# A change to a kernel

A Trainium2 kernel in raw Bass. Each change is traced through the code before it is run; then its result is given, and at the end why.

## The inputs

From the reference program:

~~~python
D_MODEL = 1024
BATCH = 1
SEQ = 256
DEPTH = 1
DEC_BATCH = 1
DEC_SEQ = 1024
PAST_LEN = 256
GRID_W = 64
N_HEADS = 8
HEAD_DIM = 64
V_DIM = 2 * HEAD_DIM
ATTN_WIDTH = N_HEADS * V_DIM
D_HYENA = D_MODEL // 2
HYENA_ORDER = 2
FILTER_EMB = 33
FILTER_HIDDEN = 64
D_FF = 4 * D_MODEL
ROPE_THETA = 10000.0
EPS = 1e-6
Q_BLOCK = 128
DECAY_TARGET = 1e-2
FAST_DECAY_PCT = 0.3
SLOW_DECAY_PCT = 1.5
Q_COLS = N_HEADS * 2 * HEAD_DIM
K_COLS = N_HEADS * 2 * HEAD_DIM
V_COLS = N_HEADS * V_DIM
HY_COLS = 3 * D_HYENA
GATE_COLS = 2 * D_MODEL
IN_COLS = Q_COLS + K_COLS + V_COLS + HY_COLS + GATE_COLS
SPLITS = (Q_COLS, Q_COLS + K_COLS, Q_COLS + K_COLS + V_COLS, Q_COLS + K_COLS + V_COLS + HY_COLS)
kernel_name = "diff_hyena_prefix_dit_step"
~~~

The reference program's inputs, by name, type and shape:

~~~text
x_prompt: float32 [1, 256, 1024]
x_sample: float32 [1, 1024, 1024]
cache_k: float32 [1, 1, 256, 8, 2, 64]
cache_v: float32 [1, 1, 256, 8, 128]
c: float32 [1, 1024]
c_ctx: float32 [1024]
w_ada: float32 [1, 1024, 6144]
b_ada: float32 [1, 6144]
norm1_g: float32 [1, 1024]
norm2_g: float32 [1, 1024]
w_in: float32 [1, 1024, 6656]
lam_q1: float32 [1, 64]
lam_k1: float32 [1, 64]
lam_q2: float32 [1, 64]
lam_k2: float32 [1, 64]
attn_subln_g: float32 [1, 128]
conv_w: float32 [1, 3, 1536]
conv_b: float32 [1, 1536]
filt_w1: float32 [1, 33, 64]
filt_b1: float32 [1, 64]
filt_w2: float32 [1, 64, 64]
filt_b2: float32 [1, 64]
filt_w3: float32 [1, 64, 2048]
filt_freq: float32 [1, 64]
hy_bias: float32 [1, 2, 512]
w_br_attn: float32 [1, 1024, 1024]
w_br_hy: float32 [1, 512, 1024]
w_out: float32 [1, 1024, 1024]
w_up: float32 [1, 1024, 4096]
w_down: float32 [1, 4096, 1024]
final_g: float32 [1024]
~~~

## The kernel

This version passes the check below. Parts that the changes do not touch are left out, as marked.

~~~python
from contextlib import ExitStack, contextmanager
import math
import numpy as np
import concourse.bass as bass
from concourse import mybir
F32 = mybir.dt.float32
F32R = mybir.dt.float32r
ALU = mybir.AluOpType
ACT = mybir.ActivationFunctionType
AX = mybir.AxisListType
P = 128
D = 1024
KD = D // P
CTX, LAT, PAST = 256, 1024, 256
T = CTX + LAT
# ... lines 16 to 20 left out
HEADS, HD, VD = 8, 64, 128
CH = 512
# ... lines 23 to 27 left out
Q_U, K_U, U_U, G_U = 8, 8, 12, 16
# ... lines 29 to 33 left out
class Room:
    def __init__(self, nc, name, ctx):
        self.nc, self.name, self.ctx, self.sems = nc, name, ctx, []
    def sb(self, name, shape, dt=F32):
        return self.ctx.enter_context(self.nc.sbuf_tensor(f"{self.name}_{name}", shape, dt))
    def bank(self, name):
        return self.ctx.enter_context(self.nc.psum_tensor(f"{self.name}_{name}", [P, 512], F32))
    def place(self):
        return (self.nc.sbuf_base + 31) // 32 * 32
    def over(self, name, offset, shape, dt=F32):
        return self.nc.alloc_sbuf_tensor_at(f"{self.name}_{name}", shape, dt, offset=offset)
    def sem(self, name):
        self.sems.append(self.nc.alloc_semaphore(name=f"{self.name}_{name}"))
        return self.sems[-1]
# ... lines 48 to 61 left out
def products(pe, out, w_hi, w_lo, x_hi, x_lo, first, last):
    pe.matmul(out, w_hi, x_hi, start=first, stop=False)
    pe.matmul(out, w_hi, x_lo, start=False, stop=False)
    return pe.matmul(out, w_lo, x_hi, start=False, stop=last)
N_QK = Q_U + K_U
QUARTERS = 4
NB = D // 512
CTX_Q, LAT_Q = CTX // P, LAT // P
UNITS = CTX_Q + LAT_Q
KEYS = CTX + PAST + LAT
KEY_LAT = CTX + PAST
# ... lines 73 to 98 stand in the diff
        (hi_done, lo_done, out_mm, quarter, evac, tables_in, cache_in, new_k_out, prep, rotated, part_h, part_l,
         part_out, cond_in, sigm, silu, ada_dot, fin) = (st.sem(n) for n in (
            "hi_done", "lo_done", "out_mm", "quarter", "evac", "tables_in", "cache_in", "new_k_out", "prep", "rotated",
            "part_h", "part_l", "part_out", "cond_in", "sigm", "silu", "ada_dot", "fin"))
        block = st.block()
        def width(n):
            return KEYS if n % 2 else T
        def v_uses(s, x):
            return sum(1 + (V_ORDER[y][1] < CTX_Q) for y in range(s, x, 4))
        def latent(n):
            return slice(KEY_LAT if n % 2 else CTX, width(n))
# ... lines 110 to 117 stand in the diff
                if n >= 2:
                    sp.wait_ge(ada_dot, 2 * n - 2)
                sp.dma_start(wa[n % 2][:], g.d["w_adaT"][n]).then_inc(wa_in[n % 2], 16)
            def store_parts(n):
                sp.wait_ge(part_l, n + 1)
# ... lines 123 to 139 stand in the diff
                    store_parts(n - 2)
                if n % 2:
# ... lines 142 to 149 left out
                if n % 2:
                    sp.dma_start(g.new_k[n // 2], qk[1][:, 0:CTX]).then_inc(new_k_out, 16)
# ... lines 152 to 154 left out
            for n in (N_QK - 2, N_QK - 1):
                store_parts(n)
            load(N_QK + 5)
            late = iter(range(sum(ADA_AT), WITH_ADA))
# ... lines 159 to 164 stand in the diff
                sp.wait_ge(evac, QK_O + x + 1)
                cols = slice(n * 512, (n + 1) * 512)
                dst = g.v[t, :, cols]
                sp.dma_start(dst, vo[x % 4][:]).then_inc(v_stored[x % 4], 16)
                if t < CTX_Q:
                    sp.dma_start(g.new_v[t, :, cols], vo[x % 4][:]).then_inc(v_stored[x % 4], 16)
            for s in range(4):
                sp.wait_ge(v_stored[s], 16 * v_uses(s, len(V_ORDER)))
            sp.wait_ge(part_out, 32 * N_QK)
            sp.wait_ge(new_k_out, 16 * K_U)
# ... lines 175 to 181 stand in the diff
                    act.wait_ge(out_mm, QK_O + TT)
                elif j >= N_QK + QUARTERS:
                    act.wait_ge(quarter, j - N_QK - QUARTERS + 1)
                act.activation(w_hi[j % QUARTERS][:], raw[j % 2][:], ACT.Copy).then_inc(hi_done, 1)
            def upper(n):
                act.wait_ge(rotated, n + 1)
                if n % 2:
                    act.wait_ge(cache_in, 16 * (n // 2 + 1))
# ... lines 190 to 197 stand in the diff
            for n in range(N_QK):
                weights(n + 3)
                if n >= 2:
                    upper(n - 2)
                    act.wait_ge(part_l, n - 1)
                    if n % 2:
                        act.wait_ge(new_k_out, 16 * (n // 2))
                for c, (at, m) in enumerate(CHUNKS):
                    to = at + PAST if n % 2 and c else at
                    act.wait_ge(out_mm, n * NC + c + 1)
                    act.activation(qk[n % 2][:, to:to + m], bank[(n * NC + c) % 8][:, 0:m], ACT.Copy
                                   ).then_inc(evac, 1)
            weights(N_QK + 3)
            for n in (N_QK - 2, N_QK - 1):
# ... lines 212 to 221 stand in the diff
                s, at = n % 2, latent(n)
                pool.wait_ge(swp_in[s], 64 * (n // 2 + 1))
                if n == 0:
                    pool.wait_ge(tables_in, 64)
                whole = qk[1][:, at] if n % 2 else qk[0][:]
                pool.tensor_tensor(whole, whole, cos[s][:], ALU.mult)
# ... lines 228 to 235 stand in the diff
                    rotate(n - 1)
            weights(N_QK + 3)
# ... lines 238 to 248 stand in the diff
                        pe.wait_ge(evac, o - 7)
                    for k in range(KD):
                        mm = products(pe, bank[o % 8][:, 0:m], w_hi[s][:, k], w_lo[s][:, k], h_hi[:, k, at:at + m],
                                      h_lo[:, k, at:at + m], k == 0, k == KD - 1)
                    mm.then_inc(out_mm, 1)
            wv_hi, wv_lo = ([w[s][:].rearrange("p (k x) c -> p k (x c)", k=2) for s in range(QUARTERS)]
                            for w in (w_hi, w_lo))
            o = QK_O
            for n in range(NB):
                for group in value_groups(n):
# ... lines 259 to 265 stand in the diff
                                k = 2 * kq + kk
                                mm = products(pe, bank[(o + x) % 8][:], h_hi[:, k, tok], h_lo[:, k, tok],
                                              wv_hi[kq][:, kk], wv_lo[kq][:, kk], k == 0, k == KD - 1)
                            if kq == QUARTERS - 1:
# ... lines 270 to 274 left out
        def _(dve):
            def lower(n):
                dve.wait_ge(part_h, n + 1)
                dve.tensor_tensor(part_lo[:, 0:width(n)], qk[n % 2][:], part_hi[:, 0:width(n)], ALU.subtract
                                  ).then_inc(part_l, 1)
# ... lines 280 to 298 left out
            for x in range(len(V_ORDER)):
                for _ in range(ADA_LATE.get(x, 0)):
                    modulation(next(late))
# ... lines 302 to 304 left out
                dve.tensor_copy(vo[x % 4][:], bank[(QK_O + x) % 8][:]).then_inc(evac, 1)
            dve.wait_ge(ada_dot, 2 * WITH_ADA)
            for s in range(2):
                m = dve.tensor_tensor(g.mod[:, FIRST_ADA:ADA_U, s], mod2[:, :, s], g.bada[:, FIRST_ADA:ADA_U],
# ... lines 309 to 314 stand in the diff
    return (0, CTX) if u % UNITS < CTX_Q else (CTX, PAST + LAT)
def key_chunks(n):
    return [(at, min(512, n - at)) for at in range(0, n, 512)]
def block_groups(u):
    nb = unit_keys(u)[1] // P
    return [(at, min(TBLOCKS, nb - at)) for at in range(0, nb, TBLOCKS)]
GROUPS_BEFORE = [0]
for _u in range(ALL_UNITS):
    GROUPS_BEFORE.append(GROUPS_BEFORE[-1] + len(block_groups(_u)))
def stage_attention(nc, g, h_hi, h_lo, l0_all, ss_all):
    N = U_U + G_U
# ... lines 326 to 331 stand in the diff
    THIRDS = [(0, 432), (432, 424), (856, 424)]
    AT = []
    for col, tok, m in ((1, 0, CTX), (CTX + 2, CTX, LAT)):
# ... lines 335 to 348 stand in the diff
        a = st.sb("a", [P, PAST + LAT])
        aT = st.sb("aT", [P, (PAST + LAT) // P, P])
# ... lines 351 to 358 left out
        raw_in, qk_in, v_in, gate_out, o_stored, qk, maxed, exped = ([st.sem(f"{n}{s}") for s in range(2)] for n in (
            "raw_in", "qk_in", "v_in", "gate_out", "o_stored", "qk", "maxed", "exped"))
        (hi_done, lo_done, out_mm, evac, cw_in, cleared, middle, left, convolved, conv_out, small, combined, turned,
         moved, pv, o_out, o_squared, hy_v_in) = (st.sem(n) for n in (
# ... lines 363 to 368 left out
        def unit_ended_at(u):
            return u // 3 if u % 3 == 0 and u // 3 < N else None
# ... lines 371 to 378 stand in the diff
                if h >= 2:
                    sp.wait_ge(pv, (h - 1) * UNITS)
# ... lines 381 to 388 stand in the diff
            load_v(1)
            for u in range(STEPS):
                j = unit_split_at(u)
                if j is not None and j + 1 < N:
                    load(j + 1)
# ... lines 394 to 420 left out
        def _(pool):
            def load_qk(h):
                s = h % 2
                if h >= 2:
                    for m in range(2):
                        pool.wait_ge(qk[m], (h - 1) * UNITS)
# ... lines 427 to 438 stand in the diff
                    weights(j)
                h, r = divmod(u, UNITS)
                if r == 0 and 1 <= h < HEADS - 1:
                    load_qk(h + 1)
        @block.tensor
# ... lines 444 to 450 stand in the diff
                        for k in range(KD):
                            mm = products(pe, out_bank[:, 0:m], w_hi[n % 2][:, k], w_lo[n % 2][:, k],
                                          h_hi[:, k, at:at + m], h_lo[:, k, at:at + m], k == 0, k == KD - 1)
# ... lines 454 to 513 left out
                project(KD - sum(fill[:1 + groups]))
            values(ALL_UNITS - 1)
# ... lines 516 to 522 stand in the diff
            def evacuate(x):
                n, c = divmod(x, NC)
# ... lines 525 to 555 left out
            def output(u):
# ... lines 557 to 562 left out
                act.activation(o[:, r], turn_bank[:, 0:VD], ACT.Copy).then_inc(o_out, 1)
            def move(u, r):
# ... lines 565 to 572 stand in the diff
                evacuate(FIRST_OUTS - 1 + u)
                j = unit_split_at(u)
                if j is not None:
                    weights(j)
# ... lines 577 to 592 left out
        def _(dve):
# ... lines 594 to 625 left out
            def square_sum(u):
# ... lines 627 to 630 left out
                dve.scalar_tensor_tensor(out=o_sq[:], in0=o[:, r], scalar=1.0, in1=o[:, r], op0=ALU.mult, op1=ALU.mult,
                                         accum_out=ss_all[:, u:u + 1]).then_inc(o_squared, 1)
# ... lines 633 to 651 left out
LAT_FT, CTX_FT = LAT // P, CTX // P
FTILES = LAT_FT + CTX_FT
HALF_T = [LAT // 2 // P, CTX // 2 // P]
# ... lines 655 to 684 left out
def stage_head(nc, g, h_hi, h_lo, h_at):
    LAM_INIT = 0.8 - 0.6 * math.exp(0.0)
    NB = 3
    UN, RUNS_OF = filter_units(), filter_runs()
    M, R = len(UN), len(RUNS_OF)
    CTX_DONE = R + FILT_CTX_U
    RUN_AT = [x for x, (_, part) in enumerate(RUNS_OF) if part != "even"] + [R]
    EVENS = [sum(part == "even" for _, part in RUNS_OF[:x]) for x in range(R + 1)]
    BY_SP = 2 * R - 6
# ... lines 694 to 699 left out
    assert ADA_FIRST + sum(ADA_BY_PAIR) == FIRST_ADA
    PAIRS = HALF_T[0] + HALF_T[1]
    NL = 4 * HALF_T[0] + 1
    NX = 4 * HALF_T[1]
    SLOTS = [0]
    for p in range(PAIRS):
        SLOTS.append(SLOTS[-1] + (5 if p == 0 else 4))
# ... lines 707 to 712 stand in the diff
        xc_hi = st.sb("xchi", [P, NX, CH], F32R)
        tab = [st.sb(f"tab{s}", [P, 2, KU, P], F32R) for s in range(TAB_SLOTS)]
        OB = 4
        ob = [st.sb(f"ob{s}", [P, CH]) for s in range(OB)]
        stream = [st.sb(f"in{s}", [P, T]) for s in range(STREAM)]
        acc = st.sb("acc", [P, T])
        row, half = 4 * T, 4 * CH
        f_hi, f_lo = (st.over(n, h_at + i * row, [P, N], F32R) for i, n in enumerate(("fhi", "flo")))
        at = h_at + 2 * row
# ... lines 722 to 732 left out
        at = x_at + 4 * NL * CH
# ... lines 734 to 738 left out
        raw, sg = st.sb("cond", [P, KD, 2]), st.sb("sg", [P, KD, 2])
# ... lines 740 to 749 left out
        (net_in, cond_in, w3_in, late_in, decay_in, cleared, made_const, sig, done, lam_mm, lam_e, w3s, net_mm, net_y,
         net_h, fs) = (st.sem(x) for x in (
            "net_in", "cond_in", "w3_in", "late_in", "decay_in", "cleared", "made_const", "sig", "done", "lam_mm", "lam_e",
            "w3s", "net_mm", "net_y", "net_h", "fs"))
        (taps, mixed, split_hi, split_lo, spec_mm, scaled, crossed, step_done, made, ada_mm, mod_done, a_done, nothing) = (
            st.sem(x) for x in ("taps", "mixed", "split_hi", "split_lo", "spec_mm", "scaled", "crossed", "step_done",
                                "made", "ada_mm", "mod_done", "a_done", "nothing"))
        (squared, summed, token_sums, tot_done, var_done, std_done, rstd_done, rows_mm, rows_done, spread, r_done, xa_done, h_h, shifted) = (
            st.sem(x) for x in ("squared", "summed", "token_sums", "tot_done", "var_done", "std_done", "rstd_done", "rows_mm", "rows_done",
                                "spread", "r_done", "xa_done", "h_h", "shifted"))
        h_l = [st.sem(f"h_l{s}") for s in range(STREAM)]
# ... lines 761 to 766 stand in the diff
            return x_hi[:, x] if x < NL else xc_hi[:, x - NL]
        def lo_of(x):
            return x_lo[:, x] if x < NL else xc_lo[:, x - NL]
        def slots_before(k):
            return k // PAIRS * SPLITS + SLOTS[k % PAIRS]
        def slots(p):
            if p < HALF_T[0]:
# ... lines 774 to 817 left out
        def stored_by(x):
            first = x % OB if x < BY_SP else BY_SP + (x - BY_SP) % OB
# ... lines 820 to 831 left out
        def _(sp):
            def load(i):
                if i >= STREAM:
                    kind, n = ITEMS[i - STREAM]
                    if kind == "h":
                        sp.wait_ge(h_l[n % STREAM], n // STREAM + 1)
                    elif kind == "ada":
                        sp.wait_ge(ada_mm, n + 1)
                    elif n in LATE_SUMS:
                        sp.wait_ge(token_sums, LATE_SUMS.index(n) + 2)
                    else:
                        sp.wait_ge(summed, n + 1)
                kind, n = ITEMS[i]
                if kind == "ada":
                    dst, src = stream[i % STREAM][:, 0:D], g.d["w_ada"][n].rearrange("p k c -> p (k c)")
                else:
                    dst, src = stream[i % STREAM][:], g.d["xT"][n]
                sp.dma_start(dst, src).then_inc(stream_in[i % STREAM], 16)
# ... lines 850 to 855 left out
            load(1)
            sp.dma_start(decay[:], g.d["decay"]).then_inc(decay_in, 16)
            load(2)
            for dst, src in ((g.bada, g.d["b_ada"]), (g.n1, g.d["n1"]), (g.n2, g.d["n2"]), (g.fg, g.d["fg"]),
                             (g.subln, g.d["subln"]), (wf, g.d["wf"]), (pick, g.d["pick"])):
                sp.dma_start(dst[:], src).then_inc(late_in, 16)
            for o in range(2):
# ... lines 863 to 868 stand in the diff
                sp.wait_ge(*stored_by(x))
            sp.wait_ge(nothing, 32)
        @block.gpsimd
        def _(pool):
            def load_table(m):
                used = slice(0, len(operands(m % M)))
                pool.dma_start(tab[m % TAB_SLOTS][:, :, used], g.d["filt_tab"][m % M][:, :, used]
# ... lines 876 to 881 left out
            for o in range(2):
# ... lines 883 to 892 left out
                for u in range(M):
                    m = o * M + u
                    if m + TAB_SLOTS < 2 * M:
                        pool.wait_ge(spec_mm, unit_end(m))
                        load_table(m + TAB_SLOTS)
                    for x in range(o * R + RUN_AT[u], o * R + RUN_AT[u + 1]):
                        if x < BY_SP:
                            store(pool, x)
                    for k in POOL_LOWS if o else ():
                        if RUN_AT[u] <= FILT_CTX_U + 2 * k < RUN_AT[u + 1]:
# ... lines 903 to 908 stand in the diff
            def modulation(count):
                for n in range(ada_at[0], ada_at[0] + count):
# ... lines 911 to 957 left out
            for o in range(2):
# ... lines 959 to 977 left out
                for u in range(M):
# ... lines 979 to 992 left out
                    for i, part in enumerate(parts):
# ... lines 994 to 999 left out
                        mm.then_inc(spec_mm, 1)
# ... lines 1001 to 1013 left out
        def _(act):
            def split(o, p):
                k = o * PAIRS + p
                act.wait_ge(made, k + 1)
                for i, x in enumerate(slots(p)):
                    act.activation(hi_of(x), eo[k % 2][:, i], ACT.Copy).then_inc(split_hi, 1)
# ... lines 1020 to 1023 left out
            def scale(x):
                act.wait_ge(spec_mm, x + 1)
# ... lines 1026 to 1028 left out
                act.activation(ob[x % OB][:], bank[x % NB][:], ACT.Copy, scale=wf[:, w:w + 1]).then_inc(scaled, 1)
            def shift(k):
                i = H_AT + k
                act.wait_ge(xa_done, k + 1)
                if k == 0:
                    act.wait_ge(spec_mm, CTX_DONE)
# ... lines 1035 to 1042 left out
                act.wait_ge(shifted, POOL_LOWS.index(k) + 1)
                act.activation(h_hi[:, k], dst[:], ACT.Copy).then_inc(h_h, 1)
            act.wait_ge(cond_in, 32)
            act.activation(sg[:], raw[:], ACT.Sigmoid).then_inc(sig, 1)
            act.wait_ge(done, 4)
            act.activation(lam_x[:], lam_s[:], ACT.Exp).then_inc(lam_e, 1)
            for n in range(2):
                for i, (at, m) in enumerate(NET_CH):
                    act.wait_ge(net_y, n * NET + i + 1)
                    act.activation(h[:, at:at + m], y[:, at:at + m], ACT.Sin).then_inc(net_h, 1)
                    if n == 0 and i == 0:
                        act.wait_ge(w3s, 2)
                        act.activation(w3_hi[:], w3[:], ACT.Copy).then_inc(w3s, 1)
                    if n == 1:
                        act.wait_ge(net_h, NET + i + 1)
                        act.activation(f_hi[:, at:at + m], h[:, at:at + m], ACT.Copy).then_inc(fs, 1)
# ... lines 1059 to 1066 left out
            act.wait_ge(spec_mm, R)
# ... lines 1068 to 1074 left out
            for c, (at, m) in enumerate(CHUNKS):
                ins = act.activation(acc[:, at:at + m], spread_bank[c][:, 0:m], ACT.Copy)
            ins.then_inc(r_done, 1)
            for x in range(R):
                if RUNS_OF[x][1] != "even":
                    scale(R + x)
# ... lines 1081 to 1086 stand in the diff
            def step(ins):
                ins.then_inc(step_done, 1)
# ... lines 1089 to 1161 left out
            def cross(x):
# ... lines 1163 to 1165 left out
                dve.wait_ge(spec_mm, x + 1)
# ... lines 1167 to 1202 left out
            dve.tensor_tensor(w3[HID:P], w3_raw[HID:P, 0], w3_raw[HID:P, 1], ALU.subtract).then_inc(w3s, 1)
# ... lines 1204 to 1249 left out
            for x in range(R):
                if RUNS_OF[x][1] == "even":
                    cross(R + x)
                k, odd = divmod(x - FILT_CTX_U, 2)
                if odd == 0 and 0 <= k < KD:
                    if k + 1 < KD:
# ... lines 1256 to 1261 stand in the diff
    return slice(first + tile * P, first + (tile + 1) * P)
def folded_columns(mirror, tile):
    if not mirror:
        return stored_columns(mirror, tile)
    first, L, tile = (CTX, LAT, tile) if tile < HALF_T[0] else (0, CTX, tile - HALF_T[0])
    last = first + L - 1 - tile * P
# ... lines 1268 to 1295 left out
def stage_hyena(nc, g, z, v_at):
    JOBS = [(mirror, tile) for tile in range(HT) for mirror in range(2)]
    LAT_JOBS = 2 * HALF_T[0]
    with stage(nc, "hy") as st:
# ... lines 1300 to 1315 left out
        (bias_in, runs, folded, fold_hi, fold_lo, fwd_read, g_ready, g_hi, g_lo, biased, p_copied, q_read, zdone,
         step_sem, v_turned, z_moved, x1_in, x1_turned) = (st.sem(x) for x in names)
        tab_in = [st.sem(f"tab_in{s}") for s in range(TAB_SLOTS)]
        spec_in = [st.sem(f"spec_in{s}") for s in range(2)]
# ... lines 1320 to 1335 left out
        def _(pe):
# ... lines 1337 to 1368 left out
            def forward(o, j, c, tiles, last):
                hi, lo = (e_hi, e_lo) if even_tile(j) == (c == 0) else (o_hi, o_lo)
                unit, at = (2 * j + c, 0) if j < LAT_FT else (FWD_U - 1, 2 * (j - LAT_FT) + c - HALF_T[0])
                m = o * NU + unit
                first = 0 if j < LAT_FT else HALF_T[0]
# ... lines 1374 to 1382 left out
            for o in range(2):
# ... lines 1384 to 1400 left out
                for i in range(HT):
# ... lines 1402 to 1408 left out
                    for x, (q, half) in enumerate(PARTS):
                        hi, lo = (gs_hi, gs_lo) if half else (gc_hi, gc_lo)
# ... lines 1411 to 1429 left out
        def _(act):
            def move_z(i):
                for mirror in range(2):
                    n = 2 * i + mirror
                    act.wait_ge(v_turned, n + 1)
                    act.activation(z[mirror][:, i], bank[4 + n % 4][:], ACT.Copy).then_inc(z_moved, 1)
            def split_fold(n):
                act.wait_ge(folded, n + 1)
                act.activation(e_hi[:, n % HT], scr[n % 2][:, 0], ACT.Copy).then_inc(fold_hi, 1)
                act.activation(o_hi[:, n % HT], scr[n % 2][:, 1], ACT.Copy).then_inc(fold_hi, 1)
            def split_product(n):
                j = n % FTILES
                act.wait_ge(g_ready, n + 1)
                act.activation(gc_hi[:, j], scr[n % 2][:, 0], ACT.Copy).then_inc(g_hi, 1)
                act.activation(gs_hi[:, j], scr[n % 2][:, 2], ACT.Copy).then_inc(g_hi, 1)
# ... lines 1445 to 1449 left out
            for o in range(2):
                for j in range(FTILES):
                    split_product(o * FTILES + j)
                for i in range(HT):
# ... lines 1454 to 1459 left out
                    act.activation(p_sb[n % 2][:], bank[4 + 2 * (n % 2)][:], ACT.Copy).then_inc(p_copied, 1)
# ... lines 1461 to 1504 left out
        def _(dve):
# ... lines 1506 to 1510 left out
            def fold(n):
# ... lines 1512 to 1517 left out
                dve.tensor_tensor(scr[n % 2][:, 1], z[0][:, i], z[1][:, i], ALU.subtract).then_inc(folded, 1)
# ... lines 1519 to 1523 left out
            def product_low(n):
                j = n % FTILES
                dve.wait_ge(g_hi, 2 * n + 2)
                dve.tensor_tensor(gc_lo[:, j], scr[n % 2][:, 0], gc_hi[:, j], ALU.subtract).then_inc(g_lo, 1)
                dve.tensor_tensor(gs_lo[:, j], scr[n % 2][:, 2], gs_hi[:, j], ALU.subtract).then_inc(g_lo, 1)
# ... lines 1529 to 1533 left out
            for o in range(2):
# ... lines 1535 to 1554 left out
                for i in range(HT):
# ... lines 1556 to 1563 left out
                    dve.tensor_tensor(z[1][:, i], p_sb[n % 2][:], q[:], ALU.subtract).then_inc(q_read, 1)
# ... lines 1565 to 1581 left out
def stage_merge(nc, g, z, z_at, l0_all, ss_all):
    K = HEADS + CHT
# ... lines 1584 to 1592 left out
    with stage(nc, "mg") as st:
# ... lines 1594 to 1598 left out
        first_at = st.place()
        o_first = st.sb("o0", [P, ON_Z * UNITS, VD])
        o_last = st.over("o1", z_at, [P, ON_Z * UNITS, VD])
        size = 4 * K * P
        w_raw1 = st.over("raw1", x2_at, [P, K, P])
        w_hi1, w_lo1 = (st.over(n, x2_at + (i + 1) * size, [P, K, P], F32R) for i, n in enumerate(("whi1", "wlo1")))
        raw, w_hi, w_lo = (w_raw0, w_raw1), (w_hi0, w_hi1), (w_lo0, w_lo1)
# ... lines 1606 to 1610 left out
        raw_in, gate_in, stored = ([st.sem(f"{n}{s}") for s in range(2)] for n in ("raw_in", "gate_in", "stored"))
        o_in = [st.sem(f"o_in{h}") for h in range(HEADS)]
        x_in = [st.sem(f"x_in{s}") for s in range(2)]
        hi_done, lo_done, sig, mm, gated, summed = (
            st.sem(x) for x in ("hi_done", "lo_done", "sig", "mm", "gated", "summed"))
        oh_turned, oh_gated, oh_h, oh_l, small, stdd, scaled_act, scaled_dve, o_turned, o_h, o_l = (
            st.sem(x) for x in ("oh_turned", "oh_gated", "oh_h", "oh_l", "small", "stdd", "scaled_act", "scaled_dve",
# ... lines 1618 to 1626 left out
        def _(sp):
            def load_w(n, s):
                sp.dma_start(raw[s][:], g.d["w_br"][n]).then_inc(raw_in[s], 16)
# ... lines 1630 to 1651 left out
            for n in range(KD):
                s = n % 2
                if n + 2 < KD:
                    sp.wait_ge(lo_done, n + 1)
# ... lines 1656 to 1664 left out
        def _(act):
            def weights(n):
                s = n % 2
                act.wait_ge(raw_in[s], 16 * (n // 2 + 1))
                if n >= 2:
                    act.wait_ge(mm, NC * (n - 1))
                act.activation(w_hi[s][:], raw[s][:], ACT.Copy).then_inc(hi_done, 1)
# ... lines 1672 to 1689 left out
            for n in range(len(JOBS)):
                act.wait_ge(oh_gated, n + 1)
                act.activation(o_hi[:, 0:CHT, block_columns(n)], oh[n % OH][:], ACT.Copy).then_inc(oh_h, 1)
# ... lines 1693 to 1706 left out
        def _(pool):
            def weights(n):
                pool.wait_ge(hi_done, n + 1)
                pool.tensor_tensor(w_lo[n % 2][:], raw[n % 2][:], w_hi[n % 2][:], ALU.subtract).then_inc(lo_done, 1)
# ... lines 1711 to 1772 left out
        def _(dve):
            def lower_oh(n):
                dve.wait_ge(oh_h, n + 1)
                dve.tensor_tensor(o_lo[:, 0:CHT, block_columns(n)], oh[n % OH][:], o_hi[:, 0:CHT, block_columns(n)],
                                  ALU.subtract).then_inc(oh_l, 1)
# ... lines 1778 to 1783 left out
            def lower(h):
                for i, (r, n) in enumerate(GROUP_OF):
# ... lines 1786 to 1788 left out
                    dve.scalar_tensor_tensor(out=o_lo[:, CHT + h, cols], in0=turn_bank[q % 2][:, 0:n * P],
                                             scalar=g.subln[:], in1=o_hi[:, CHT + h, cols], op0=ALU.mult,
                                             op1=ALU.subtract).then_inc(o_l, 1)
            dve.tensor_tensor(e2[:], l0_all[:], l0_all[:], ALU.mult).then_inc(small, 1)
# ... lines 1793 to 1826 left out
W_SLOTS = 4
# ... lines 1828 to 1846 left out
def stage_tail(nc, g):
# ... lines 1848 to 1851 left out
    for x, (kind, unit, _, _) in enumerate(JOBS):
# ... lines 1853 to 1859 left out
    with stage(nc, "tl") as st:
        x1 = st.sb("x1", [P, KD, T])
        hi_at = st.place()
        hi, lo = (st.sb(x, [P, KD, T], F32R) for x in ("hi", "lo"))
        raw = [st.sb(f"raw{s}", [P, KD, P]) for s in range(2)]
        w_hi = [st.sb(f"whi{s}", [P, KD, P], F32R) for s in range(W_SLOTS)]
        w_lo = [st.sb(f"wlo{s}", [P, KD, P], F32R) for s in range(W_SLOTS)]
# ... lines 1867 to 1880 left out
        raw_in = [st.sem(f"raw_in{s}") for s in range(2)]
        m_in = [st.sem(f"m_in{s}") for s in range(RAW)]
        x_in, hi_done, lo_done, m_h, m_l, mm, added, relu, squared, u_h, u_l, a_done = (st.sem(x) for x in (
            "x_in", "hi_done", "lo_done", "m_h", "m_l", "mm", "added", "relu", "squared", "u_h", "u_l", "a_done"))
        sq_done, summed, sums, var_done, std_done, rstd_done, diag_done, spread, xa_done, h_h, h_l, scaled, stored = (
            st.sem(x) for x in ("sq_done", "summed", "sums", "var_done", "std_done", "rstd_done", "diag_done",
# ... lines 1887 to 1895 left out
        def _(sp):
            def load(j):
                if j >= 2:
                    sp.wait_ge(lo_done, j - 1)
                sp.dma_start(raw[j % 2][:], g.d["w_tail"][j]).then_inc(raw_in[j % 2], 16)
# ... lines 1901 to 1916 left out
        def _(act):
            def weights(j):
                if j >= W_UNITS:
                    return
                act.wait_ge(raw_in[j % 2], 16 * (j // 2 + 1))
                if j >= W_SLOTS:
                    act.wait_ge(mm, LAST_OF[j - W_SLOTS] + 1)
                act.activation(w_hi[j % W_SLOTS][:], raw[j % 2][:], ACT.Copy).then_inc(hi_done, 1)
# ... lines 1925 to 1942 left out
            def rectify(x):
# ... lines 1944 to 1951 left out
                act.activation(u_hi[:, k, at:at + m], r[o % 2][:, 0:m], ACT.Copy).then_inc(u_h, 1)
            weights(0)
            for k in range(KD):
                act.wait_ge(m_in[k % RAW], 16 * (k // RAW + 1))
                act.activation(hi[:, k], m_raw[k % RAW][:], ACT.Copy).then_inc(m_h, 1)
# ... lines 1957 to 1992 left out
        def _(pool):
            def weights(j):
                if j >= W_UNITS:
                    return
                pool.wait_ge(hi_done, j + 1)
                pool.tensor_tensor(w_lo[j % W_SLOTS][:], raw[j % 2][:], w_hi[j % W_SLOTS][:], ALU.subtract
                                   ).then_inc(lo_done, 1)
# ... lines 2000 to 2011 left out
        def _(pe):
# ... lines 2013 to 2027 left out
            def job(x):
                kind, unit, n, c = JOBS[x]
                pe.wait_ge(lo_done, unit + 1)
# ... lines 2031 to 2050 left out
            pe.wait_ge(lo_done, 1)
# ... lines 2052 to 2062 left out
            for k in range(2):
                pe.wait_ge(lo_done, KD + k + 1)
# ... lines 2065 to 2086 left out
        def _(dve):
# ... lines 2088 to 2146 left out
            for k in range(KD):
                dve.wait_ge(m_h, k + 1)
                dve.tensor_tensor(lo[:, k], m_raw[k % RAW][:], hi[:, k], ALU.subtract).then_inc(m_l, 1)
# ... lines 2150 to 2194 left out
def build(nc, d, scratch="Internal"):
# ... lines 2196 to 2210 left out
    with stage(nc, "all") as st:
# ... lines 2212 to 2218 left out
        l0_all, ss_all = (st.sb(n, [P, HEADS * UNITS]) for n in ("l0", "ss"))
        with stage(nc, "h") as hs:
# ... lines 2221 to 2228 stand in the diff
            z = [zs.sb(n, [P, HT, CH]) for n in ("F", "M")]
            stage_hyena(nc, g, z, v_at)
            stage_merge(nc, g, z, z_at, l0_all, ss_all)
# ... lines 2232 to 2261 left out
def filter_times(L):
    if L == CTX:
        return np.arange(L)
    F = np.concatenate([np.arange(0, L // 2, 2), np.arange(1, L // 2, 2)])
    M = L - F
    M[0] = L // 2
# ... lines 2268 to 2271 left out
def two_parts(a):
    a = np.ascontiguousarray(a, dtype=np.float32)
    hi = rounded(a)
# ... lines 2275 to 2336 left out
def lay_out(i):
    x = np.concatenate([i["x_prompt"][0], i["x_sample"][0]], axis=0)
    w_in = i["w_in"][0]
# ... lines 2340 to 2385 left out
~~~

## The check

Each version is built for the chip and then run in the instruction-level simulator with its race detector on. The run must end, and the outputs must be finite and agree with the reference within bounds. A version can fail by a data race, a semaphore race, a deadlock, NaN or inf, wrong values, a read of memory that it has not written, or a refusal by the build. The simulator fills memory that was never written with NaN and refuses most reads of bytes that still belong to an earlier tile.

## Change 1, to the kernel above

~~~diff
--- before.py
+++ after.py
@@ -73,26 +73,43 @@
 def value_groups(n):
     singles = range(4, 6) if n == 0 else range(4, TT)
     return [(0, 1, 2, 3)] + [(t,) for t in singles] + ([(6, 7, 8, 9)] if n == 0 else [])
-def stage_heads(nc, g, h_hi, h_lo):
+def stage_heads(nc, g, h_hi, h_lo, ahead_at):
     WITH_ADA = ADA_U - FIRST_ADA
     ADA_AT = [2] * 2 + [1] * (N_QK - 2)
     ADA_LATE = {0: 4, 4: 1, 5: 1, 6: 3, 10: 4, 15: 1}
     assert sum(ADA_AT) + sum(ADA_LATE.values()) == WITH_ADA
     V_ORDER = [(n, t) for n in range(NB) for group in value_groups(n) for t in group]
     QK_O = N_QK * NC
+    AHEAD = 2
     with stage(nc, "hd") as st:
+        first_at = st.place()
         raw = [st.sb(f"raw{s}", [P, KD, P]) for s in range(2)]
-        w_hi = [st.sb(f"whi{s}", [P, KD, P], F32R) for s in range(QUARTERS)]
-        w_lo = [st.sb(f"wlo{s}", [P, KD, P], F32R) for s in range(QUARTERS)]
+        later = {x: st.sb(x, [P, KD, P], F32R) for x in ("whi2", "whi3", "wlo2", "wlo3")}
+        assert st.place() == ahead_at[0]
+        w_hi, w_lo = ([st.sb(f"w{x}0", [P, KD, P], F32R)] for x in ("hi", "lo"))
+        vo = [st.sb("vo0", [P, 512])]
+        assert st.place() == ahead_at[1]
+        for x, w in (("hi", w_hi), ("lo", w_lo)):
+            w.append(st.sb(f"w{x}1", [P, KD, P], F32R))
+            w += [later[f"w{x}{s}"] for s in (2, 3)]
+        qk_at = st.place()
         qk = [st.sb("qt", [P, T]), st.sb("kt", [P, KEYS])]
         swp = [st.sb(f"swp{s}", [P, LAT]) for s in range(2)]
         cos = [st.sb("qcos", [P, T]), st.sb("kcos", [P, LAT])]
         sin = [st.sb("qsin", [P, LAT]), st.sb("ksin", [P, LAT])]
+        free_to = st.place()
         part_hi, part_lo = st.sb("phi", [P, KEYS], F32R), st.sb("plo", [P, KEYS], F32R)
-        vo = [st.sb(f"vo{s}", [P, 512]) for s in range(4)]
+        vo += [st.sb(f"vo{s}", [P, 512]) for s in range(1, 4)]
         wa = [st.sb(f"wa{s}", [P, D]) for s in range(2)]
         cond, prod = st.sb("cond", [P, 2, D]), st.sb("prod", [P, 2, D])
         mod2 = st.sb("mod2", [P, WITH_ADA, 2])
+        next_at = first_weights_at(first_at)
+        size = 4 * KD * P
+        assert qk_at <= next_at and next_at + 6 * size <= free_to
+        next_raw = [st.over(f"nextraw{j}", next_at + j * size, [P, KD, P]) for j in range(2)]
+        next_hi, next_lo = ([st.over(f"next{x}{j}", next_at + (2 + 2 * i + j) * size, [P, KD, P], F32R)
+                             for j in range(2)] for i, x in enumerate(("hi", "lo")))
+        next_in, next_split = st.sem("next_in"), st.sem("next_split")
         bank = [st.bank(f"b{i}") for i in range(8)]
         raw_in, wa_in, swp_in = ([st.sem(f"{x}{s}") for s in range(2)] for x in ("raw_in", "wa_in", "swp_in"))
         v_stored = [st.sem(f"vstored{s}") for s in range(4)]
@@ -110,8 +127,8 @@
         @block.sync
         def _(sp):
             def load(j):
-                if j >= 2:
-                    sp.wait_ge(lo_done, j - 1)
+                if j >= AHEAD + 2:
+                    sp.wait_ge(lo_done, j - 1 - AHEAD)
                 src = g.d["w_proj"][j // 2 + j % 2 * Q_U] if j < N_QK else g.d["w_v"][j - N_QK]
                 sp.dma_start(raw[j % 2][:], src).then_inc(raw_in[j % 2], 16)
             def load_ada(n):
@@ -123,17 +140,15 @@
                 for dst, src in ((g.k_hi, part_hi), (g.k_lo, part_lo)) if n % 2 else ((g.q_hi, part_hi),
                                                                                       (g.q_lo, part_lo)):
                     sp.dma_start(dst[n // 2], src[:, 0:width(n)].bitcast(F32)).then_inc(part_out, 16)
-            for j in range(2):
+            for j in range(AHEAD, AHEAD + 2):
                 load(j)
             sp.dma_start(cond[:], g.d["cond_rows"]).then_inc(cond_in, 16)
             for n in range(2):
                 load_ada(n)
-            load(2)
             for t, src in ((cos[0], g.d["q_cos"]), (sin[0], g.d["q_sin"]), (cos[1], g.d["k_cos"]),
                            (sin[1], g.d["k_sin"])):
                 sp.dma_start(t[:], src).then_inc(tables_in, 16)
-            for j in (3, 4):
-                load(j)
+            load(4)
             for n in range(N_QK):
                 load(n + 5)
                 if n >= 2:
@@ -159,6 +174,11 @@
             for x, (n, t) in enumerate(V_ORDER):
                 for _ in range(ADA_LATE.get(x, 0)):
                     load_ada(next(late))
+                if (n, t) == (1, 0):
+                    sp.wait_ge(part_l, N_QK)
+                    sp.wait_ge(new_k_out, 16 * K_U)
+                    for j in range(2):
+                        sp.dma_start(next_raw[j][:], g.d["w_proj"][N_QK + j]).then_inc(next_in, 16)
                 if (n, t) == (0, 6):
                     for j in range(N_QK + 6, N_QK + NB * QUARTERS):
                         load(j)
@@ -175,7 +195,7 @@
         @block.scalar
         def _(act):
             def weights(j):
-                act.wait_ge(raw_in[j % 2], 16 * (j // 2 + 1))
+                act.wait_ge(raw_in[j % 2], 16 * ((j - AHEAD) // 2 + 1))
                 if QUARTERS <= j < N_QK + QUARTERS:
                     act.wait_ge(out_mm, NC * (j - QUARTERS + 1))
                 elif j == N_QK + NB * QUARTERS - 1:
@@ -190,8 +210,6 @@
                 if n:
                     act.wait_ge(part_out, 32 * n)
                 act.activation(part_hi[:, 0:width(n)], qk[n % 2][:], ACT.Copy).then_inc(part_h, 1)
-            for j in range(2):
-                weights(j)
             act.wait_ge(cond_in, 16)
             act.activation(prod[:], cond[:], ACT.Sigmoid).then_inc(sigm, 1)
             weights(2)
@@ -212,10 +230,13 @@
                 upper(n)
             for j in range(N_QK + QUARTERS, N_QK + NB * QUARTERS):
                 weights(j)
+            act.wait_ge(next_in, 32)
+            for j in range(2):
+                act.activation(next_hi[j][:], next_raw[j][:], ACT.Copy).then_inc(next_split, 1)
         @block.gpsimd
         def _(pool):
             def weights(j):
-                pool.wait_ge(hi_done, j + 1)
+                pool.wait_ge(hi_done, j + 1 - AHEAD)
                 pool.tensor_tensor(w_lo[j % QUARTERS][:], raw[j % 2][:], w_hi[j % QUARTERS][:], ALU.subtract
                                    ).then_inc(lo_done, 1)
             def rotate(n):
@@ -228,8 +249,7 @@
                 pool.tensor_tensor(swp[s][:], swp[s][:], sin[s][:], ALU.mult).then_inc(prep, 1)
                 pool.wait_ge(prep, n + 1)
                 pool.tensor_tensor(qk[s][:, at], qk[s][:, at], swp[s][:], ALU.add).then_inc(rotated, 1)
-            for j in range(3):
-                weights(j)
+            weights(2)
             for n in range(N_QK):
                 weights(n + 3)
                 if n:
@@ -238,11 +258,15 @@
             rotate(N_QK - 1)
             for j in range(N_QK + QUARTERS, N_QK + NB * QUARTERS):
                 weights(j)
+            for j in range(2):
+                pool.wait_ge(next_split, j + 1)
+                pool.tensor_tensor(next_lo[j][:], next_raw[j][:], next_hi[j][:], ALU.subtract)
         @block.tensor
         def _(pe):
             for n in range(N_QK):
                 s = n % QUARTERS
-                pe.wait_ge(lo_done, n + 1)
+                if n >= AHEAD:
+                    pe.wait_ge(lo_done, n + 1 - AHEAD)
                 for c, (at, m) in enumerate(CHUNKS):
                     o = n * NC + c
                     if o >= 8:
@@ -259,7 +283,7 @@
                     pe.wait_ge(evac, o + len(group) - 8)
                     for kq in range(QUARTERS):
                         if group[0] == 0:
-                            pe.wait_ge(lo_done, N_QK + n * QUARTERS + kq + 1)
+                            pe.wait_ge(lo_done, N_QK + n * QUARTERS + kq + 1 - AHEAD)
                         for x, t in enumerate(group):
                             tok = slice(t * P, (t + 1) * P)
                             for kk in range(2):
@@ -309,6 +333,8 @@
                                       ALU.add)
             m.then_inc(fin, 1)
             dve.wait_ge(fin, 1)
+def first_weights_at(at):
+    return at + 8 * (T + KEYS) * 2
 ALL_UNITS = HEADS * UNITS
 TBLOCKS = 4
 def unit_keys(u):
@@ -326,6 +352,7 @@
     OUTS = N * NC
     FIRST_OUTS = NC
     STEPS = ALL_UNITS + 2
+    AHEAD = 2
     HY_V_AT = (HEADS - 1) * UNITS + 1
     assert OUTS == FIRST_OUTS + ALL_UNITS + 1
     PAD = T + 3
@@ -335,14 +362,16 @@
         AT.append((col, slice(tok, tok + m // 2), m // 2))
         AT.append((col + m // 2, slice(tok + m - 1, tok + m // 2 - 1, -1), m // 2))
     with stage(nc, "at") as st:
-        raw = [st.sb(f"raw{s}", [P, KD, P]) for s in range(2)]
-        w_hi = [st.sb(f"whi{s}", [P, KD, P], F32R) for s in range(2)]
-        w_lo = [st.sb(f"wlo{s}", [P, KD, P], F32R) for s in range(2)]
+        first_at = st.place()
         spare_at = []
         def in_turns(name, n):
             spare_at.append(st.place())
             return [st.sb(f"{name}{s}", [P, n], F32R) for s in range(2)]
         q_hi, q_lo, k_hi, k_lo = (in_turns(x, n) for x, n in (("qhi", T), ("qlo", T), ("khi", KEYS), ("klo", KEYS)))
+        assert st.place() == first_weights_at(first_at)
+        raw = [st.sb(f"raw{s}", [P, KD, P]) for s in range(2)]
+        w_hi = [st.sb(f"whi{s}", [P, KD, P], F32R) for s in range(2)]
+        w_lo = [st.sb(f"wlo{s}", [P, KD, P], F32R) for s in range(2)]
         hy_v = [st.over(f"hyv{c}", at, [P, T]) for c, at in enumerate(spare_at)]
         v = [st.sb(f"v{s}", [P, KEYS // P, VD]) for s in range(2)]
         e = [st.sb(f"e{m}", [P, PAST + LAT]) for m in range(2)]
@@ -371,8 +400,8 @@
         @block.sync
         def _(sp):
             def load(j):
-                if j >= 2:
-                    sp.wait_ge(lo_done, j - 1)
+                if j >= AHEAD + 2:
+                    sp.wait_ge(lo_done, j - 1 - AHEAD)
                 sp.dma_start(raw[j % 2][:], g.d["w_proj"][N_QK + j]).then_inc(raw_in[j % 2], 16)
             def load_v(h):
                 s = h % 2
@@ -381,8 +410,6 @@
                 sp.dma_start(v[s][:, 0:2], g.v_heads[h, :, 0:2]).then_inc(v_in[s], 16)
                 sp.dma_start(v[s][:, 2:4], g.d["cache_v"][h]).then_inc(v_in[s], 16)
                 sp.dma_start(v[s][:, 4:], g.v_heads[h, :, 2:]).then_inc(v_in[s], 16)
-            for j in range(2):
-                load(j)
             sp.dma_start(cw[:], g.d["conv"]).then_inc(cw_in, 16)
             load_v(0)
             load(2)
@@ -427,12 +454,10 @@
                 for dst, src in ((q_hi[s], g.q_hi), (k_hi[s], g.k_hi), (q_lo[s], g.q_lo), (k_lo[s], g.k_lo)):
                     pool.dma_start(dst[:], src[h]).then_inc(qk_in[s], 16)
             def weights(j):
-                pool.wait_ge(hi_done, j + 1)
+                pool.wait_ge(hi_done, j + 1 - AHEAD)
                 pool.tensor_tensor(w_lo[j % 2][:], raw[j % 2][:], w_hi[j % 2][:], ALU.subtract).then_inc(lo_done, 1)
-            load_qk(0)
-            weights(0)
-            load_qk(1)
-            weights(1)
+            for h in range(2):
+                load_qk(h)
             for u in range(STEPS):
                 j = unit_split_at(u)
                 if j is not None:
@@ -444,7 +469,8 @@
         def _(pe):
             def projection():
                 for n in range(N):
-                    pe.wait_ge(lo_done, n + 1)
+                    if n >= AHEAD:
+                        pe.wait_ge(lo_done, n + 1 - AHEAD)
                     for c, (at, m) in enumerate(THIRDS):
                         if n or c:
                             pe.wait_ge(evac, n * NC + c)
@@ -516,7 +542,7 @@
         @block.scalar
         def _(act):
             def weights(j):
-                act.wait_ge(raw_in[j % 2], 16 * (j // 2 + 1))
+                act.wait_ge(raw_in[j % 2], 16 * ((j - AHEAD) // 2 + 1))
                 if j >= 2:
                     act.wait_ge(out_mm, NC * (j - 1))
                 act.activation(w_hi[j % 2][:], raw[j % 2][:], ACT.Copy).then_inc(hi_done, 1)
@@ -565,8 +591,6 @@
                 at, nb = block_groups(u)[r]
                 act.wait_ge(turned, GROUPS_BEFORE[u] + r + 1)
                 act.activation(aT[:, at:at + nb], turn_bank[:, 0:nb * P], ACT.Copy).then_inc(moved, 1)
-            for j in range(2):
-                weights(j)
             for x in range(FIRST_OUTS - 1):
                 evacuate(x)
             for u in range(STEPS):
@@ -707,6 +731,8 @@
     SPLITS = SLOTS[PAIRS]
     ITEMS = [("ada", n) for n in range(FIRST_ADA)] + [("x", k) for k in range(KD)] + [("h", k) for k in range(KD)]
     X_AT, H_AT = FIRST_ADA, FIRST_ADA + KD
+    AHEAD = [(0, 3 * CH * 4 * HALF_T[0]), (1, NL * CH * 4)]
+    SPLIT_AT = [R - 4, R - 2]
     with stage(nc, "fd") as st:
         x_at = st.place()
         x_hi, x_lo = (st.sb(f"x{n}", [P, NL, CH], F32R) for n in ("hi", "lo"))
@@ -761,6 +787,10 @@
         stream_in = [st.sem(f"stream_in{s}") for s in range(STREAM)]
         lows = [st.sem(f"lows{p}") for p in range(PAIRS)]
         tab_in = [st.sem(f"tab_in{s}") for s in range(TAB_SLOTS)]
+        w_raw = [st.over(f"wraw{j}", x_at + 4 * KD * P * j, [P, KD, P]) for j, _ in AHEAD]
+        w_hi, w_lo = ([st.over(f"w{x}{j}", x_at + at + i * 4 * KD * P, [P, KD, P], F32R) for j, at in AHEAD]
+                      for i, x in enumerate(("hi", "lo")))
+        w_in, w_split = st.sem("w_in"), st.sem("w_split")
         stored, stored_late = ([st.sem(f"{x}{s}") for s in range(OB)] for x in ("stored", "late"))
         block = st.block()
         def hi_of(x):
@@ -863,6 +893,9 @@
                 sp.dma_start(g.spec[o, 0, 0:1, 1, :], g.d["none"]).then_inc(nothing, 16)
             for i in range(STREAM, len(ITEMS)):
                 load(i)
+            sp.wait_ge(spec_mm, R + RUN_AT[M - 4])
+            for j, _ in AHEAD:
+                sp.dma_start(w_raw[j][:], g.d["w_proj"][j * Q_U]).then_inc(w_in, 16)
             for x in range(BY_SP, 2 * R):
                 store(sp, x)
             for x in range(BY_SP - OB, 2 * R):
@@ -903,6 +936,9 @@
                             pool.wait_ge(h_h, k + 1)
                             pool.tensor_tensor(h_lo[:, k], stream[(H_AT + k) % STREAM][:], h_hi[:, k], ALU.subtract
                                                ).then_inc(h_l[k % STREAM], 1)
+            for j, _ in AHEAD:
+                pool.wait_ge(w_split, j + 1)
+                pool.tensor_tensor(w_lo[j][:], w_raw[j][:], w_hi[j][:], ALU.subtract)
         @block.tensor
         def _(pe):
             ada_at = [0]
@@ -1081,6 +1117,10 @@
                 k, odd = divmod(x - FILT_CTX_U, 2)
                 if odd == 0 and 0 <= k < KD:
                     shift(k)
+                if x in SPLIT_AT:
+                    j = SPLIT_AT.index(x)
+                    act.wait_ge(w_in, 32)
+                    act.activation(w_hi[j][:], w_raw[j][:], ACT.Copy).then_inc(w_split, 1)
         @block.vector
         def _(dve):
             steps = [0]
@@ -1256,6 +1296,7 @@
                         multiply(k + 1)
                     if k not in POOL_LOWS:
                         lower(k)
+    return [x_at + at for _, at in AHEAD]
 def stored_columns(mirror, tile):
     first, L, tile = (CTX, LAT, tile) if tile < HALF_T[0] else (0, CTX, tile - HALF_T[0])
     first += mirror * (L // 2)
@@ -2221,8 +2262,8 @@
             h_at = hs.place()
             h_hi = hs.sb("hi", [P, KD, T], F32R)
             h_lo = hs.sb("lo", [P, KD, T], F32R)
-            stage_head(nc, g, h_hi, h_lo, h_at)
-            stage_heads(nc, g, h_hi, h_lo)
+            ahead_at = stage_head(nc, g, h_hi, h_lo, h_at)
+            stage_heads(nc, g, h_hi, h_lo, ahead_at)
             v_at = stage_attention(nc, g, h_hi, h_lo, l0_all, ss_all)
         with stage(nc, "z") as zs:
             z_at = zs.place()
~~~

### Trace

1. Hunks in order.
- `stage_heads` allocations: reordered so `whi0`, `wlo0` land at `ahead_at[0]` and `whi1`, `wlo1` at `ahead_at[1]`; overlays `next_raw`, `next_hi`, `next_lo`; semaphores `next_in`, `next_split`.
- heads SP `load`: `lo_done` wait shifted by `AHEAD` = 2; first loads are 2, 3, 4.
- heads SP at `(n, t) == (1, 0)`: waits `part_l`, `new_k_out`, two DMAs into `next_raw`.
- heads ACT, Pool, PE: `raw_in`, `hi_done`, `lo_done` counts shifted; `weights(0)`, `weights(1)` removed; splits into `next_hi`, `next_lo` added.
- `stage_attention`: `raw`, `w_hi`, `w_lo` moved to `first_weights_at`; same shifts; units 0, 1 removed.
- `stage_head`: overlays `w_raw`, `w_hi`, `w_lo` on `x_hi`/`x_lo`; `w_in`, `w_split`; SP DMAs after `spec_mm`; ACT copies at `SPLIT_AT`; Pool subtracts.
- `build`: passes `ahead_at`.

2. Do the asserts hold? HALF_T = [4, 1], NL = 17, CH = 512. AHEAD offsets: 3·512·4·4 = 24576 and 17·512·4 = 34816. Each weight tile is 4·8·128 = 4096 bytes. In heads, `raw` ×2 and `later` ×4 give 24576; `whi0`, `wlo0` and `vo0` add 8192 + 2048, giving 34816. Both match when `first_at` equals `x_at`; both stages open directly after `h_lo`. `qk_at` = 43008. `next_at` = 8·(1280 + 1536)·2 = 45056, end 45056 + 24576 = 69632. `free_to` = 43008 + 5120 + 6144 + 8192 + 5120 + 4096 + 8192 = 79872, so the range assert holds. In attention 2·(5120 + 5120 + 6144 + 6144) = 45056, equal to `first_weights_at`. Total space is unchanged, since tensors only move.

3. Shifted counts in heads. ACT and Pool now run `weights(j)` from j = 2, so unit j is increment j − 1 of `hi_done` and `lo_done`. Pool waits `j + 1 - AHEAD` = j − 1. `load(4)` overwrites `raw[0]` and waits `lo_done` ≥ 1, the subtract of unit 2; `load(5)` waits 2, unit 3; `load(23)` waits 20, unit 21. `raw_in`: j = 2 and 3 wait 16, j = 4 waits 32, j = 23 waits 16·11, and slot 1 has received loads 3, 5, …, 23, eleven. PE: n = 2 waits 1, n = 15 waits 14; the value wait for unit 16 is 15, for unit 23 is 22, the last increment. Every count is reachable and exact.

4. Removed blocks in heads. `weights(0)`, `weights(1)` on ACT carried only `raw_in` waits; the sigmoid keeps `cond_in`. `load(2)`, `load(3)` no longer wait, being first writers of `raw` in the stage. ACT `weights(4)` still waits `out_mm` ≥ NC before overwriting `w_hi[0]`.

5. Who writes `whi0`, `wlo0`, `whi1`, `wlo1` before PE unit 0 and 1 read them? No instruction under those names. The bytes come from `stage_head` overlays `fd_whi0` at x_at + 24576, `fd_wlo0` at +28672, `fd_whi1` at +34816, `fd_wlo1` at +38912, the same addresses as step 2 gives. Sources: `w_proj[j * Q_U]` is 0 and 8; heads `load` formula `j // 2 + j % 2 * Q_U` gives 0 and 8. The values agree. These are raw allocations by address, not pool tiles. The Pool subtracts carry no increment, so their completion relies on the stage end; `stage` (lines 48 to 61) is left out. Whether the simulator accepts a read under a fresh `sbuf_tensor` name of bytes written under an overlay name is not settled by printed lines, and the Trainium skill does not say. This stays an open risk. Attention `whi`/`wlo` have the same form: `next_hi[j]` at +2, +3 sizes, `next_lo[j]` at +4, +5, matching `raw`, `whi`, `wlo` order, sources `w_proj[N_QK + j]`.

6. `next_raw`, `next_hi`, `next_lo` against earlier users. Offsets from `first_at`: `qt` 43008–48128, `kt` –54272, `swp0` –58368, `swp1` –62464, `qcos` –67584, `kcos` –71680. `next_raw` covers 45056–53248 (`qt`, `kt`); `next_hi` 53248–61440 (`kt`, `swp0`, `swp1`); `next_lo` 61440–69632 (`swp1`, `qcos`, `kcos`).
Last readers of `qk`: DVE `lower(15)`, ACT `upper(15)`, Pool `rotate(15)`, the `new_k` DMAs and the swap DMAs. `part_l` ≥ 16 follows `part_h` ≥ 16, which follows `rotated` ≥ 16, which follows `swp_in`, so the swap DMAs and the reads of `cos`, `swp` have ended. `new_k_out` ≥ 128 is the full count of eight stores. Part stores read `part_hi`/`part_lo`, beyond `free_to`. The DMA writes are ordered by the two waits in the hunk.

7. ACT waits `next_in` ≥ 32, the full total of two DMAs on one semaphore, so no partial count passes it. ACT writes `next_hi` after that chain. Pool waits `next_split` ≥ j + 1 and reads `next_raw[j]`, `next_hi[j]`, ordered through ACT. Its writes over `qcos`, `kcos`, `swp1` follow Pool's own rotate reads through the same chain. F32R outputs from an ACT copy and a Pool subtract in SBUF are plain engine writes; the DMAs are F32 to F32, with no cast on SP.

8. Deadlock at the SP wait? At x = 10, `(1, 0)`, SP has already waited `part_l` ≥ 16 in `store_parts(15)` and issued all `new_k` stores. ACT reaches `next_in` only after `weights(23)`, whose load came at `(0, 6)`. No cycle forms.

9. Attention counts. `load(2)` takes no wait; ACT `weights(2)` waits `raw_in[0]` ≥ 16 and `out_mm` ≥ NC; `load(4)` waits `lo_done` ≥ 1; PE n = 2 waits 1. `load_qk(0)`, `load_qk(1)` write the q/k buffers below 45056, clear of the prepared weights. `hy_v` overlays stay inside `spare_at` regions. Sound.

10. `stage_head` overlays. A slot of `x_hi` is 2048 bytes. `w_raw` covers slots 0–3 of `x_hi`; `w_hi[0]`, `w_lo[0]` cover slots 12–15; `w_hi[1]`, `w_lo[1]` cover slots 0–3 of `x_lo`. PE reads these through `operands(m)` in second-order units. The DMA waits `spec_mm` ≥ R + RUN_AT[M − 4], meaning units below M − 4 of order 1 are complete; units M − 4 to M − 1 must not read `x_hi` slots 0–3. The ACT copy at x = R − 4 follows `scale(R + x)` (`spec_mm` ≥ R + x + 1) only if that run is not "even". Pool's `w_lo` writes follow `w_split` and its own `spec_mm` waits in the table loop, which stop `TAB_SLOTS` units early. `operands`, `slots`, `filter_units` and `filter_runs` are left out, so which slots the last runs read cannot be formed. The staggered choice of three slot groups is consistent with the last units reading distinct groups, but the printed lines neither prove nor break it.

11. `w_in` ≥ 32 is the full count; `w_split` 1, 2 come in ACT order. The SP wait needs PE progress, which needs `ob` stores below BY_SP = 2R − 6 from Pool; the awaited run index lies near that bound, and runs up to R + RUN_AT[M − 4] need `scale` or `cross` of runs three banks earlier, stored by Pool if below BY_SP. The exact margin depends on unseen run counts.

12. Weighing. No printed line shows a certain fault: asserts, addresses, sources and all shifted counts agree. The riskiest printed access, the DMA into `next_raw` over `qt`/`kt`, is closed by `sp.wait_ge(part_l, N_QK)` and `sp.wait_ge(new_k_out, 16 * K_U)`. Possible faults, ranked: a race of the `stage_head` overlays with late PE reads, then a refused cross-name read. The forecast is a pass.

Verdict before the run: it passes the check (chance of passing: 62 in 100).

### Result

The version read memory that it had not written, or went out of bounds.

~~~text
RuntimeError: Attempt to read data for sbuf tensor hd_whi0 (id: 81) accessed memory that's potentially conflicting with
  - fd_whi0_72 (line 44, 
~~~

## Trying a fix

Step 5 of the trace found this as its open risk. `hd_whi0` (id 81) is the fresh name in `stage_heads` under which PE unit 0 reads; `fd_whi0_72` is the `stage_head` overlay that wrote those bytes. `line 44` belongs to `over`. The attention hand-over has the same slip.

~~~diff
--- before.py
+++ after.py
@@ -74,5 +74,5 @@
     singles = range(4, 6) if n == 0 else range(4, TT)
     return [(0, 1, 2, 3)] + [(t,) for t in singles] + ([(6, 7, 8, 9)] if n == 0 else [])
-def stage_heads(nc, g, h_hi, h_lo, ahead_at):
+def stage_heads(nc, g, h_hi, h_lo, ahead_at, ahead):
     WITH_ADA = ADA_U - FIRST_ADA
     ADA_AT = [2] * 2 + [1] * (N_QK - 2)
@@ -93,4 +93,5 @@
             w.append(st.sb(f"w{x}1", [P, KD, P], F32R))
             w += [later[f"w{x}{s}"] for s in (2, 3)]
+        w_hi[0:2], w_lo[0:2] = ahead
         qk_at = st.place()
         qk = [st.sb("qt", [P, T]), st.sb("kt", [P, KEYS])]
@@ -334,4 +335,5 @@
             m.then_inc(fin, 1)
             dve.wait_ge(fin, 1)
+    return next_hi, next_lo
 def first_weights_at(at):
     return at + 8 * (T + KEYS) * 2
@@ -348,5 +350,5 @@
 for _u in range(ALL_UNITS):
     GROUPS_BEFORE.append(GROUPS_BEFORE[-1] + len(block_groups(_u)))
-def stage_attention(nc, g, h_hi, h_lo, l0_all, ss_all):
+def stage_attention(nc, g, h_hi, h_lo, l0_all, ss_all, ahead):
     N = U_U + G_U
     OUTS = N * NC
@@ -373,4 +375,5 @@
         w_hi = [st.sb(f"whi{s}", [P, KD, P], F32R) for s in range(2)]
         w_lo = [st.sb(f"wlo{s}", [P, KD, P], F32R) for s in range(2)]
+        w_hi, w_lo = ahead
         hy_v = [st.over(f"hyv{c}", at, [P, T]) for c, at in enumerate(spare_at)]
         v = [st.sb(f"v{s}", [P, KEYS // P, VD]) for s in range(2)]
@@ -1297,5 +1300,5 @@
                     if k not in POOL_LOWS:
                         lower(k)
-    return [x_at + at for _, at in AHEAD]
+    return [x_at + at for _, at in AHEAD], (w_hi, w_lo)
 def stored_columns(mirror, tile):
     first, L, tile = (CTX, LAT, tile) if tile < HALF_T[0] else (0, CTX, tile - HALF_T[0])
@@ -2263,7 +2266,7 @@
             h_hi = hs.sb("hi", [P, KD, T], F32R)
             h_lo = hs.sb("lo", [P, KD, T], F32R)
-            ahead_at = stage_head(nc, g, h_hi, h_lo, h_at)
-            stage_heads(nc, g, h_hi, h_lo, ahead_at)
-            v_at = stage_attention(nc, g, h_hi, h_lo, l0_all, ss_all)
+            ahead_at, ahead = stage_head(nc, g, h_hi, h_lo, h_at)
+            ahead = stage_heads(nc, g, h_hi, h_lo, ahead_at, ahead)
+            v_at = stage_attention(nc, g, h_hi, h_lo, l0_all, ss_all, ahead)
         with stage(nc, "z") as zs:
             z_at = zs.place()
~~~

Each later stage now reads and rewrites the prepared weights through the tensors that wrote them, at the same addresses, while its own `st.sb` allocations still reserve the bytes. No count, address or space total changes. What remains is what the refused read may have hidden: whether the stage end orders the two Pool subtracts without an increment before PE, and whether a tensor stays usable after its stage closes. A pass is likelier than not. Chance of passing: 77 in 100.

The patched version passed the check.

The run confirms that the refused read is gone, and the check reported no race or other fault behind it; it was not made on a chip. How the stage end orders the two Pool subtracts that carry no increment stands in lines that are left out, so only the run speaks for that order. The patch quiets the check while every instruction touches the same bytes in the same order, and gives up nothing of the change. The attention hand-over was mended in the same try, but no run tested it alone. The allocations `whi0`, `whi1`, `wlo0`, `wlo1` that `stage_heads` and `stage_attention` make with `st.sb` now only reserve space.

## Why change 1 failed

The rule is in the check's statement: the simulator refuses most reads of bytes that still belong to an earlier tile. Before the change, `weights(0)` and `weights(1)` wrote these buffers under their own names first. With them removed, the first write to `w_hi[0]` is `weights(4)`, which waits for `out_mm` ≥ NC, after unit 0's reads. The patch leaves every address and wait of the changed version as it was, so the refusal was about the name through which the bytes were read.

The trace in hindsight. Step 5 reached the fault and then left it as "not settled by printed lines". The check's text makes a refusal likely, since the simulator "refuses most reads of bytes that still belong to an earlier tile". The remark "raw allocations by address, not pool tiles" is true, but equal addresses do not suffice for this check.

Step 12 was false in "No printed line shows a certain fault" and ranked this read below a possible overlay race. The patched version keeps those overlay lines and the simulator reported no race there. Step 9's "Sound" missed the same unwritten names in attention. The offsets and semaphore counts of steps 2, 3, 6 and 10 recount correctly.

To carry over. When a change prepares data in one stage for the next, check that the reader uses the handle the writer wrote through. Most reads of a freshly allocated tensor at the same address, made before any write under its own name, are refused by this simulator even when the addresses agree.
